# A change to a kernel

A Trainium2 kernel in raw Bass. Each change is traced through the code before it is run; then its result is given, and at the end why.

## The inputs

From the reference program:

~~~python
D_MODEL = 2048
BATCH = 1
SEQ = 256
DEPTH = 1
PLE_DIM = 256
CHUNK = 128
SGU_GROUPS = 8
SGU_GROUP_DIM = 128
SGU_WIDTH = SGU_GROUPS * SGU_GROUP_DIM
SB_HEADS = 8
SB_HEAD_DIM = 128
SB_WIDTH = SB_HEADS * SB_HEAD_DIM
Q_BLOCK = 128
FFN_HIDDEN = ((8 * D_MODEL + 3 * 256 - 1) // (3 * 256)) * 256
EPS = 1e-6
IN_COLS = 2 * SGU_WIDTH + 3 * SB_WIDTH + 2 * D_MODEL
N_MEM = 256
D_MIX = D_MODEL
D_CONV = 3 * D_MIX // 8
D_POOL = 3 * D_MIX // 8
D_XATT = D_MIX // 4
CONV_HEAD_DIM = 128
CONV_HEADS = D_CONV // CONV_HEAD_DIM
CONV_WIDTH = 3
POOL_WINDOWS = (2, 4, 8, 16)
POOL_GROUPS = len(POOL_WINDOWS)
POOL_GROUP_DIM = D_POOL // POOL_GROUPS
XATT_HEADS = 4
XATT_HEAD_DIM = D_XATT // XATT_HEADS
D_FF = ((8 * D_MODEL // 3 + 255) // 256) * 256
FFN_CONV_WIDTH = 3
D_IN = 3 * D_CONV + D_POOL + D_XATT
_drawn_inputs = setup_inputs
def setup_inputs(seed=0):
    out = dict(first_inputs(seed))
    for name, value in second_inputs(seed + 1).items():
        if name != "x":
            out[name + "_2"] = value
    return out
def setup_inputs(seed=0):
    import zlib
    import numpy as np
    out = dict(_drawn_inputs(seed))
    spreads = {}
    factors = {'sgu_norm_g': 4.246,
     'q_norm_g': 6.023,
     'k_norm_g': 6.213,
     'ple_norm_g': 6.022,
     'g_mem_2': 8.0,
     'pool_scale_2': 8.798,
     'ffn_conv_b_2': 26.861,
     'g_ffn_2': 5.13}
    for name, (base, spread) in spreads.items():
        noise = np.random.default_rng([zlib.crc32(name.encode()), seed]).standard_normal(out[name].shape)
        drawn = base * np.exp(spread * noise) if base else spread * noise
        out[name] = __import__('jax').numpy.asarray(drawn.astype(out[name].dtype))
    for name, factor in factors.items():
        out[name] = (out[name] * factor).astype(out[name].dtype)
    return out
~~~

## The kernel

This version passes the check below. Parts that the changes do not touch are left out, as marked.

~~~python
from contextlib import ExitStack
import numpy as np
import concourse.bass as bass
from concourse import mybir
P = 128
T = 256
D = 2048
FF = 5632
KF = FF // P
# ... lines 10 to 16 stand in the diff
F32 = mybir.dt.float32
FR = mybir.dt.float32r
AX_X = mybir.AxisListType.X
GAINS = (
    ("attn", 16), ("gq", 1), ("gk", 1), ("sgu", 8), ("ffn", 16), ("ple", 16), ("mix", 16), ("mem", 16),
    ("ffn2", 16), ("conv", 18), ("pscale", 6), ("fconv", 264), ("fbias", 88),
    ("inv", 6), ("m4", 6), ("m8", 6), ("m16", 6), ("inv16", 96),
)
COL = {}
for _name, _n in GAINS:
    COL[_name] = sum(n for _, n in GAINS[:len(COL)])
NCONST = sum(n for _, n in GAINS)
POOL_TILES = ((0, 0), (0, 1), (1, 0), (1, 1), (1, 2), (2, 1), (2, 2))
MIX_ORDER = (12, 14, 0, 6, 8, 10, 2, 4)
class Queue:
    def __init__(self, sem):
        self.sem = sem
# ... lines 34 to 36 left out
    def wait(self, tokens):
        for token in tokens:
            if token is None:
                continue
            if isinstance(token, list):
                self.wait(token)
                continue
            sem, value = token
            if self.waited.get(sem.name, 0) < value:
                self.waited[sem.name] = value
                self.ops.append(lambda e, s=sem, v=value: e.wait_ge(s, v))
    def do(self, fn, *tokens):
        self.wait(tokens)
        self.n += 1
        self.ops.append(lambda e: fn(e).then_inc(self.sem, 1))
        return (self.sem, self.n)
    def plain(self, fn, *tokens):
        self.wait(tokens)
        self.ops.append(fn)
# ... lines 56 to 58 left out
class Loads:
    def __init__(self, queue):
        self.queue = queue
        self.count = {}
    def load(self, sem, dst, src, *tokens):
        self.count[sem.name] = self.count.get(sem.name, 0) + 16
        self.queue.plain(lambda e: e.dma_start(dst, src).then_inc(sem, 16), *tokens)
        return (sem, self.count[sem.name])
class Parts:
    def __init__(self, hi, lo, n):
        self.hi = hi
        self.lo = lo
        self.ready = [None] * n
class Chunk:
    def __init__(self, kind, after):
        self.kind = kind
        self.after = after
        self.drained = []
        self.last = None
        self.done = None
def two_block_kernel(nc, t, out):
    with ExitStack() as ctx:
        def sem(name):
            return ctx.enter_context(nc.semaphore(name))
# ... lines 83 to 105 left out
        raw = view("raw", [P, RAW, G], o_raw)
        wh = view("wh", [P, RING, G], o_wh, FR)
        wl = view("wl", [P, RING, G], o_wl, FR)
        X = view("X", [P, 2, D], o_x)
        cst = view("cst", [P, NCONST + 1], o_c)
# ... lines 111 to 119 left out
        YQ = Y.rearrange("p (q g c j) -> p q g c j", q=4, g=2, c=4)
        ZT = Z.rearrange("p (a g c j) -> p c g a j", a=4, g=2, c=4)
        ZA = Z.rearrange("p (a e) -> p a e", a=4)
        TA = tmp[:, 0:1024]
        ST = TA.rearrange("p (b c) -> p b c", b=2)
        TB = tmp[:, 1024:2048]
        strict = mats[:, 2, :]
        SUMS = stat[:, 0:8].rearrange("p (b n) -> p b n", b=2)
# ... lines 128 to 131 left out
        RT = small[:, 0:2]
        RTM = small[:, 2:4]
        SS = small[:, 4:20]
        gqs = cst[:, NCONST:NCONST + 1]
        one = stat[:, 40:41]
        vt = small[:, 20:22]
        wt = small[:, 22:24]
# ... lines 139 to 146 left out
        h1 = parts("h1", o_a, o_a + 16384, 16)
# ... lines 148 to 150 left out
        K = 1024
# ... lines 152 to 156 left out
        XT = view("XT", [P, 16, T], o_b + 32 * K)
# ... lines 158 to 169 left out
        act1 = parts("act1", o_b, o_b + 44 * K, KF)
        act2 = parts("act2", o_b, o_b + 44 * K, KF)
        x3g = parts("x3g", o_b, o_b + 16 * K, 16)
        MR = view("MR", [P, 16, T], o_b + 32 * K)
        mix = parts("mix", o_b + 32 * K, o_b + 48 * K, 16)
        mg = parts("mg", o_b + 48 * K, o_b + 64 * K, 16)
        PR = view("PR", [P, 2, T], o_b + 80 * K)
        pp = parts("pp", o_b + 82 * K, o_b + 84 * K, 2)
        Z1 = view("Z1", [P, 10, T], o_b + 64 * K)
        KX = view("KX", [P, 4, T], o_a + 28 * K)
        VX = view("VX", [P, 2, 512], o_b + 80 * K)
        Z2 = view("Z2", [P, 12, T], o_a)
        pool = parts("pool", o_a + 16384, o_a + 16384 + 6 * K, 6)
# ... lines 183 to 188 stand in the diff
        s_turn = [sem(f"s_turn{i}") for i in range(4)]
        s_rows = [sem(f"s_rows{i}") for i in range(2)]
        rows_out = nc.dram_tensor("rows", (2, P, 1024), F32, kind="Internal").ap()
        sp = Queue(sem("s_sp"))
        pe = Queue(sem("s_pe"))
        act = Queue(sem("s_act"))
# ... lines 195 to 200 stand in the diff
        granules = []
        todo = {}
        def at(step, fn):
            todo.setdefault(step, []).append(fn)
        def gemm_chunk(src, kind, operand, order, after=None, index=0, bank=None, between=()):
            chunk = Chunk(kind, after)
            if bank is None:
                chunk.before = chunks[-2] if len(chunks) > 1 else None
                chunk.bank = 2 * (len(chunks) % 2)
                chunks.append(chunk)
            else:
                chunk.bank = bank
                chunk.before = None
            for i, k0 in enumerate(order):
                for fn in (f for j, f in between if j == i):
                    fn()
                granules.append((chunk, src[index, i], operand, k0, i == 0, i == len(order) - 1))
            chunk.last = len(granules) - 1
            if after is not None:
                at(chunk.last + RING, lambda s=chunk.last + RING: after(s, chunk))
# ... lines 221 to 223 left out
        def banks(chunk):
            b = chunk.bank
            return ps[:, b, :], ps[:, b + 1, :]
        def fold(sq, first, *tokens):
            k = dve.do(lambda e: e.tensor_tensor(sq[:, 0:512], sq[:, 0:512], sq[:, 512:1024], ALU.add), *tokens)
            if first:
                return dve.do(lambda e: e.tensor_tensor(part[:], sq[:, 0:T], sq[:, T:2 * T], ALU.add), k,
                              part_tok.get("pe"), part_tok.get("inv"))
            k = dve.do(lambda e: e.tensor_tensor(sq[:, 0:T], sq[:, 0:T], sq[:, T:2 * T], ALU.add), k)
            return dve.do(lambda e: e.tensor_tensor(part[:], part[:], sq[:, 0:T], ALU.add), k)
        def norm_sum(p_tok, norm):
            for b in range(2):
                norm["sum"] = pe.do(lambda e, b=b: e.matmul(ps[:, 6, b:b + 1], part[:, b * P:(b + 1) * P],
                                                            one, start=True, stop=True), p_tok, bank_free[6])
            part_tok["pe"] = norm["sum"]
        def norm_end(step, norm):
            rt = norm["rt"]
            def root():
                v = dve.do(lambda e: e.tensor_scalar(vt, ps[:, 6, 0:2], 1.0 / D, EPS, ALU.mult, ALU.add), norm["sum"])
                bank_free[6] = v
                norm["v"] = act.do(lambda e: e.activation(rt, vt, ACT.Sqrt), v)
            def invert():
                norm["tok"] = inverse(rt, vt, wt, norm["v"])
# ... lines 247 to 249 left out
        def squares(n, tok, norm):
            for b in range(2):
                norm["sq"] = act.do(lambda e, b=b: e.activation(TB[:, 512 * b:512 * b + 512],
                                                                X[:, b, 512 * n:512 * n + 512], ACT.Square,
                                                                accum_out=SUMS[:, b, n:n + 1]),
                                    tok, part_tok.get("tb"))
            part_tok["tb"] = norm["sq"]
        def rows_root(norm):
            k = dve.do(lambda e: e.tensor_reduce(vt, SUMS, AX_X, ALU.add), norm["sq"])
            v = dve.do(lambda e: e.tensor_scalar(vt, vt, 1.0 / D, EPS, ALU.mult, ALU.add), k)
            norm["v"] = act.do(lambda e: e.activation(norm["rt"], vt, ACT.Sqrt), v)
        def rows_invert(norm):
            norm["tok"] = inverse(norm["rt"], vt, wt, norm["v"])
        def inverse(r, v, w, *tokens):
            return newton(r, v, w, dve.do(lambda e: e.reciprocal(r, r), *tokens))
# ... lines 265 to 268 left out
        def spread(step, j, src, src_tok, gname, dest, free, norm, gap=4):
            got = {}
            def first():
                got["hi"] = []
                for c in range(4 * j, 4 * j + 4):
                    got["hi"].append(act.do(lambda e, c=c: e.activation(dest.hi[:, c, :], src[:, c, :], ACT.Copy,
                                                                        scale=gain(gname, c)), src_tok(), free()))
# ... lines 276 to 297 left out
        def turn(src, *tokens):
            n = turned["n"]
            turned["n"] += 1
            for b in range(2):
                done = dve.do(lambda e, b=b: e.transpose(YQ[:, :, b].rearrange("p q c j -> p c q j"),
# ... lines 303 to 312 left out
        def split_turned(dest, c, tok):
            for h in range(2):
                hi_, lo_ = (tiles(x[:, c:c + 4, :])[:, :, h] for x in (dest.hi, dest.lo))
                hi = act.do(lambda e, o=hi_, h=h: e.copy(o, ZT[:, :, h]), tok)
                lo = dve.do(lambda e, o=lo_, i=hi_, h=h: e.tensor_tensor(o, ZT[:, :, h], i.bitcast(F32), ALU.subtract), hi)
# ... lines 318 to 320 left out
        def turn_now(src, tok, bk):
            for c in range(4):
                for b in range(2):
                    at_ = (c % 2) * T + b * P
                    done = pe.do(lambda e, c=c, b=b, at_=at_: e.transpose(
                        ps[:, bk + c // 2, at_:at_ + P], src[:, b, c * P:(c + 1) * P], ident[:]),
                        tok, bank_free[bk], bank_free[bk + 1], got_mats["ident"])
            return done
        def turned_tile(bk, c):
            return ps[:, bk + c // 2, (c % 2) * T:(c % 2 + 1) * T]
        def tiles(x):
            return x.rearrange("p c (g a j) -> p c g a j", g=2, a=4)
        def unfold(s, n, tok, gname, dest, free, norm):
            g = {}
            xs = X[:, :, 512 * n:512 * n + 512]
            soon = n == 3 and norm is not norm4
            def a():
                squares(n, tok, norm)
                if not soon:
                    g["t"] = turn(xs, tok)
            def b():
                if soon:
                    g["t"] = turn_now(xs, tok, 6)
                for i in range(4):
                    c = 4 * n + i
                    src = turned_tile(6, i) if soon else ZT[:, i:i + 1]
                    as_src = (lambda v, c=c: v[:, c, :]) if soon else (lambda v, c=c: tiles(v[:, c:c + 1, :]))
                    hi = act.do(lambda e, c=c, s=src, f=as_src: e.activation(f(dest.hi), s, ACT.Copy, scale=gain(gname, c)),
                                g["t"], free())
                    if soon and i % 2 == 0:
                        first = (c, src, as_src)
                        continue
                    for c, src, as_src in ((first, (c, src, as_src)) if soon else ((c, src, as_src),)):
                        for h in range(1 if soon else 2):
                            half = (lambda v: v) if soon else (lambda v, h=h: v[:, 0, h])
                            dest.ready[c] = dve.do(lambda e, c=c, s=src, f=as_src, h=half: e.scalar_tensor_tensor(
                                h(f(dest.lo)), h(s), gain(gname, c), h(f(dest.hi).bitcast(F32)), ALU.mult, ALU.subtract),
                                hi)
                if soon:
                    bank_free[6] = bank_free[7] = [hi, dest.ready[c]]
                else:
                    turned["z"] = [hi, dest.ready[c]]
            at(s + 1, a)
            at(s + (3 if soon else 8), b)
            if n == 3:
                at(s + 3, lambda: rows_root(norm))
                at(s + 4, lambda: rows_invert(norm))
        def residual(gname, dest, norm, free, n):
            def after(s, chunk):
                tok = [dve.do(lambda e, b=b: e.tensor_tensor(
                    X[:, b, 512 * n:512 * n + 512], banks(chunk)[b], X[:, b, 512 * n:512 * n + 512], ALU.add),
                    chunk.done, got_mats["x"]) for b in range(2)]
                chunk.drained = list(tok)
                unfold(s, n, tok, gname, dest, free, norm)
            return after
        st_tok = {}
        norm1 = {"rt": RT}
        norm2 = {"rt": RT}
        norm3 = {"rt": RT}
        norm4 = {"rt": RT}
        normm = {"rt": RTM}
# ... lines 382 to 413 stand in the diff
            def a():
                g["sq"] = act.do(lambda e: e.activation(sq, XT[:, 4 * j:4 * j + 4, :].rearrange("p k t -> p (k t)"),
                                                        ACT.Square), t_x[2 * j + 1], sq_tok.get(j - 2))
            def b():
                sq_tok[j] = part_tok["tb"] = fold(sq, j == 0, g["sq"], sq_tok.get(j - 1))
            at(7 + j, a)
            at(8 + j, b)
            if j == 3:
                at(13, lambda: norm_sum(sq_tok[3], norm1))
                norm_end(14, norm1)
        def constants():
            act.wait([got_mats["cst"]])
            dve.wait([got_mats["cst"]])
            got_mats["mats"] = act.do(lambda e: e.copy(mats_r[:], mats_in[:]), got_mats["raw"])
            got_mats["gq"] = dve.do(lambda e: e.tensor_scalar(gqs, gain("gq", 0), float(P) ** -0.5, None, ALU.mult))
# ... lines 429 to 432 left out
        def after_vsgu(n):
            def after(s, chunk):
                sl = slice(512 * n, 512 * n + 512)
# ... lines 436 to 438 left out
                def z():
                    for b in range(2):
                        tok.append(act.do(lambda e, b=b: e.activation(VS[:, b, sl], banks(chunk)[b],
                                                                      ACT.Gelu_apprx_tanh, scale=RT[:, b:b + 1]),
                                          chunk.done, norm1["tok"]))
# ... lines 444 to 447 left out
                def a():
                    g["sq"] = act.do(lambda e: e.activation(TA.rearrange("p (b c) -> p b c", b=2), VS[:, :, sl],
                                                            ACT.Square), tok)
                def b():
                    k = dve.do(lambda e: e.tensor_reduce(ss, TA.rearrange("p (g c) -> p g c", c=P), AX_X, ALU.add),
                               g["sq"])
                    g["s"] = dve.do(lambda e: e.tensor_scalar(sv, ss, 1.0 / P, EPS, ALU.mult, ALU.add), k)
                def c():
                    g["v"] = act.do(lambda e: e.activation(ss, sv, ACT.Sqrt), g["s"])
                def d():
                    g["r"] = inverse(ss, sv, SW[:, 0:8], g["v"])
                    for b in range(2):
                        v = VS[:, b, sl].rearrange("p (g c) -> p g c", c=P)
                        vs_tok[n] = dve.do(lambda e, b=b, v=v: e.tensor_tensor(
                            v, v, ss[:, 4 * b:4 * b + 4].unsqueeze(2).broadcast_to([P, 4, P]), ALU.mult), g["r"], tok)
# ... lines 463 to 466 left out
            return after
        vs_tok = {}
        u_tok = {}
        def after_u(n):
            def after(s, chunk):
                rows = rows1[n]
                g = {}
                def a():
                    g["u"] = [act.do(lambda e, b=b: e.activation(rows[:, b, :], banks(chunk)[b], ACT.Gelu_apprx_tanh,
                                                                 scale=RT[:, b:b + 1]), chunk.done, norm1["tok"])
                              for b in range(2)]
                    chunk.drained = g["u"]
                def b():
                    g["t"] = turn(rows, g["u"])
                    rows_tok[n] = turned["rows"]
# ... lines 482 to 502 left out
            def a():
                for i in range(2):
                    for b in range(2):
                        gg = 2 * q + i
                        g["mm"] = pe.do(lambda e, i=i, b=b, gg=gg: e.matmul(
                            ps[:, bk, i * T + b * P:i * T + b * P + P], VS[:, b, gg * P:(gg + 1) * P], WS[:, gg, :],
                            start=True, stop=True), vs_tok[q // 2], got_mats["wsm"], bank_free[bk])
            def b():
                g["y"] = []
                for i in range(2):
                    gg = 2 * q + i
                    m = TA[:, i * T:(i + 1) * T].rearrange("p (b t) -> p b t", b=2)
                    tok = dve.do(lambda e, i=i, gg=gg, m=m: e.scalar_tensor_tensor(
                        m, ps[:, bk, i * T:(i + 1) * T].rearrange("p (b t) -> p b t", b=2), gain("sgu", gg),
                        BS[:, gg, :].unsqueeze(1).broadcast_to([P, 2, P]), ALU.mult, ALU.add), g["mm"])
                    bank_free[bk] = tok
                    g["y"].append(dve.do(lambda e, i=i, gg=gg: e.tensor_tensor(U[:, gg, :], U[:, gg, :],
                                                                               TA[:, i * T:(i + 1) * T], ALU.mult),
                                         tok, u_tok[q // 2]))
# ... lines 522 to 531 left out
        def after_qk(dst, g_ap, n):
            def after(s, chunk):
                rows = rows1[n]
                g = {}
                def a():
                    g["sq"] = [act.do(lambda e, b=b: e.activation(TB[:, 512 * b:512 * b + 512], banks(chunk)[b],
                                                                  ACT.Square, scale=RT[:, b:b + 1]),
                                      chunk.done, part_tok["tb"]) for b in range(2)]
                def b():
                    k = dve.do(lambda e: e.tensor_reduce(HS, TB.rearrange("p (g c) -> p g c", c=P), AX_X, ALU.add), g["sq"])
                    part_tok["tb"] = k
                    g["s"] = dve.do(lambda e: e.tensor_scalar(HV, HS, 1.0 / P, EPS, ALU.mult, ALU.add), k)
# ... lines 544 to 572 left out
        def after_va(n):
            def after(s, chunk):
                sl = slice(512 * n, 512 * n + 512)
                tok = [act.do(lambda e, b=b: e.activation(VA[:, b, sl], banks(chunk)[b], ACT.Copy,
                                                          scale=RT[:, b:b + 1]), chunk.done) for b in range(2)]
# ... lines 578 to 581 left out
        def after_gate(n):
            def after(s, chunk):
# ... lines 584 to 604 left out
        def head(step, h):
# ... lines 606 to 632 left out
                g["lo"] = dve.do(lambda e: e.tensor_tensor(TL[:], LM, TH[:].bitcast(F32), ALU.subtract), g["hi"])
            def f3():
                pe.wait([g["lo"], bank_free[5]])
# ... lines 636 to 665 left out
        def after_ua(n):
            def after(s, chunk):
# ... lines 668 to 671 left out
        def after_ub(n):
            def after(s, chunk):
# ... lines 674 to 679 left out
                def a():
                    g["t"] = turn(ST, m)
                    st_tok["free"] = turned["rows"]
                def now():
                    done = st_tok["free"] = turn_now(ST, m, 6)
# ... lines 685 to 692 left out
                def b():
                    split_turned(merged, 4 * n, g["t"])
# ... lines 695 to 706 left out
        def after_ffn1(n):
            def after(s, chunk):
                g = {}
                h0 = T * (n % 2)
                def z():
                    g["s"] = [act.do(lambda e, b=b: e.activation(ST[:, b, h0:h0 + T], banks(chunk)[b][:, 0:T], ACT.Silu,
                                                                 scale=RT[:, b:b + 1]),
# ... lines 714 to 718 left out
                def a():
                    g["t"] = turn(ST, g["m"])
                    st_tok["free"] = turned["rows"]
                def b():
                    split_turned(act1, 2 * n - 2, g["t"])
# ... lines 724 to 747 left out
        def after_pgate(n):
            def after(s, chunk):
# ... lines 750 to 755 left out
        def after_ple(n):
            def after(s, chunk):
                def a():
                    tok = [dve.do(lambda e, b=b: e.tensor_tensor(ST[:, b, :], banks(chunk)[b], ST[:, b, :], ALU.mult),
                                  chunk.done, gate_tok[n]) for b in range(2)]
                    chunk.drained = list(tok)
                    bank_free[4] = bank_free[5] = tok
                    xs = X[:, :, 512 * n:512 * n + 512]
                    xt = st_tok["free"] = dve.do(lambda e: e.tensor_tensor(xs, xs, ST, ALU.add), tok)
                    unfold(s, n, xt, "mix", x3g, lambda: out1.done, norm4)
# ... lines 766 to 772 left out
        def after_z(name, uses, scale, norm):
            def after(s, chunk):
                g = {}
                def a():
                    g["st"] = stage_rows(chunk, rows2, scale, norm["tok"], rows2_tok.get("free"))
                def b():
                    g["t"] = turn(rows2, g["st"])
                    rows2_tok["free"] = turned["rows"]
# ... lines 781 to 800 left out
                def now():
                    done = rows2_tok["free"] = turn_now(rows2, g["st"], 6)
# ... lines 803 to 818 left out
        def after_vx(s, chunk):
            kv_tok["v"] = [act.do(lambda e, b=b: e.activation(VX[:, b, :], banks(chunk)[b], ACT.Copy,
                                                              scale=RTM[:, b:b + 1]), chunk.done, normm["tok"])
# ... lines 822 to 833 left out
        def xhead(step, h):
# ... lines 835 to 842 left out
            def f1():
# ... lines 844 to 846 left out
                for b in range(2):
                    g["e"] = act.do(lambda e, b=b: e.activation(pr[:, b * T:(b + 1) * T], ps[:, 4, b * T:(b + 1) * T],
                                                                ACT.Exp, bias=nb[:, b:b + 1], scale=SC,
                                                                accum_out=sums[:, b:b + 1]),
# ... lines 851 to 887 left out
        def pool_tile(step, i):
# ... lines 889 to 891 left out
            def a():
                k0 = dve.do(lambda e: e.tensor_tensor(W1[:, 1:], v[:, 1:], v[:, 0:T - 1], ALU.add),
                            z_tok[1], z_tok[2], part_tok["tb"], pt_tok.get(i - 1))
                g["k"] = [k0, dve.do(lambda e: e.tensor_copy(W1[:, 0:1], v[:, 0:1]))]
                g["at"] = (W1, W2, 2)
                widen(flags[:1])
            def widen(which):
                for f in which:
                    src, dst, sh = g["at"]
# ... lines 901 to 913 left out
            def b():
                g["hi"] = act.do(lambda e: e.copy(pool.hi[:, i, :], v), g["v"], kv_last.done)
# ... lines 916 to 927 left out
            def a():
                g["o"] = act.do(lambda e: e.activation(CW[:, j, :], CU[:, j, :], ACT.Copy, scale=gain("conv", 12 + j)),
                                conv_tok[j])
            def b():
                o = dve.do(lambda e: e.scalar_tensor_tensor(CW[:, j, 1:], CU[:, j, 0:T - 1], gain("conv", 6 + j),
                                                            CW[:, j, 1:], ALU.mult, ALU.add), g["o"])
                conv_tok[j] = dve.do(lambda e: e.scalar_tensor_tensor(CW[:, j, 2:], CU[:, j, 0:T - 2], gain("conv", j),
                                                                      CW[:, j, 2:], ALU.mult, ALU.add), o)
# ... lines 936 to 939 left out
            def a():
                g["hi"] = act.do(lambda e: e.copy(mix.hi[:, j:j + 2, :], CU[:, j:j + 2, :]), conv_tok[j])
            def b():
                mix.ready[j] = mix.ready[j + 1] = dve.do(lambda e: e.tensor_tensor(
                    mix.lo[:, j:j + 2, :], CU[:, j:j + 2, :], mix.hi[:, j:j + 2, :].bitcast(F32), ALU.subtract), g["hi"])
# ... lines 945 to 955 left out
        def after_pool(q):
            def after(s, chunk):
# ... lines 958 to 967 left out
                chunk.drained = [mix.ready[6 + 3 * q + 2]]
# ... lines 969 to 973 left out
        for n in range(4):
            gemm_chunk(t["w_out"], "N", mix, MIX_ORDER, residual("ffn2", x4g, norm5, lambda: None, n), n,
                       between=((2, lambda: pool_product(1)),) if n == 0 else ())
        def after_ffn2(n):
            def after(s, chunk):
                bk = 4 + 2 * (n % 2)
                F = ps[:, bk:bk + 2, :].rearrange("p b (k t) -> p (b k) t", k=2)
                C = TB.rearrange("p (k t) -> p k t", k=4)
                g = {}
                def z():
                    g["st"] = stage_rows(chunk, ST, RT, norm5["tok"], st_tok.get("free"))
# ... lines 985 to 987 left out
                lo = act2.lo[:, 2 * n:2 * n + 2, :].rearrange("p k t -> p (k t)")
                def a():
                    g["c"] = [act.do(lambda e, c=c: e.activation(C[:, c, :], F[:, c, :], ACT.Identity,
                                                                 scale=gain("fconv", 176 + 4 * n + c),
                                                                 bias=gain("fbias", 4 * n + c)), g["t"], part_tok["tb"])
                              for c in range(4)]
                def b():
                    g["o"] = []
                    for c in range(4):
                        o = dve.do(lambda e, c=c: e.scalar_tensor_tensor(
                            C[:, c, 1:], F[:, c, 0:T - 1], gain("fconv", 88 + 4 * n + c), C[:, c, 1:],
                            ALU.mult, ALU.add), g["c"][c])
                        g["o"].append(o)
                    for c in range(4):
                        g["o"][c] = dve.do(lambda e, c=c: e.scalar_tensor_tensor(
                            C[:, c, 2:], F[:, c, 0:T - 2], gain("fconv", 4 * n + c), C[:, c, 2:],
                            ALU.mult, ALU.add), g["o"][c])
                    bank_free[bk] = bank_free[bk + 1] = [g["c"], g["o"]]
                def c_():
                    g["s"] = act.do(lambda e: e.activation(TB[:, 0:512], TB[:, 0:512], ACT.Silu), g["o"])
                def d():
                    g["m"] = dve.do(lambda e: e.tensor_tensor(TB[:, 0:512], TB[:, 0:512], TB[:, 512:1024], ALU.mult),
                                    g["s"])
                def f():
                    g["hi"] = act.do(lambda e: e.copy(hi, TB[:, 0:512]), g["m"])
                def h():
                    tk = dve.do(lambda e: e.tensor_tensor(lo, TB[:, 0:512], hi.bitcast(F32), ALU.subtract), g["hi"])
                    act2.ready[2 * n] = act2.ready[2 * n + 1] = tk
                    part_tok["tb"] = tk
                z()
                at(s + 2, y)
                for i, fn in enumerate((a, b, c_, d, f, h)):
                    at(s + 2 + i, fn)
            return after
        for n in range(22):
            last_up = gemm_chunk(t["w_up2"], "N", x4g, pairs16, after_ffn2(n), n)
        fin = {}
        def load_gf():
            fin["gf"] = loads.load(s_gf, GF[:], t["gfin"].partition_broadcast(P), last_up.done)
        at(len(granules) + RING, load_gf)
        def store(b, c0, c1, tok):
            fin["out"] = loads.load(s_out, out[:, b, c0:c1], X[:, b, c0:c1], tok)
        def after_down(n):
# ... lines 1031 to 1071 stand in the diff
        lo_tok = [None] * total
        pe_tok = [None] * total
# ... lines 1074 to 1081 stand in the diff
            need = [lo_tok[i]]
            if first and chunk.before is not None:
                assert chunk.before.drained
                need.append(chunk.before.drained)
            if chunk.bank >= 4:
                need += [x for x in (bank_free[chunk.bank], bank_free[chunk.bank + 1]) if x is not None]
            if chunk.kind == "P":
# ... lines 1089 to 1102 stand in the diff
                    w_lo = wl[:, r, 512 * a:512 * a + 512]
                    x_hi = operand.hi[:, k, b * P:(b + 1) * P]
                    x_lo = operand.lo[:, k, b * P:(b + 1) * P]
                    start = first and a == 0
                    stop = last and a == 1
                    mms += [(bk[b], x_hi, w_hi, start, False), (bk[b], x_hi, w_lo, False, False),
                            (bk[b], x_lo, w_hi, False, stop)]
            else:
                opened = set()
                for n, (k, c, wi) in enumerate(tiles):
                    dst = bk[c // 2][:, (c % 2) * T:(c % 2 + 1) * T]
                    w_hi = wh[:, r, P * wi:P * wi + P]
                    w_lo = wl[:, r, P * wi:P * wi + P]
                    start = first and c // 2 not in opened
                    opened.add(c // 2)
# ... lines 1118 to 1130 stand in the diff
        def load_rows(q):
            got_mats["x"] = loads.load(s_x, X[:, :, 512 * q:512 * q + 512], t["x"][:, :, 512 * q:512 * q + 512])
        def load_constants():
# ... lines 1134 to 1140 stand in the diff
        beside = {6: lambda: load_x(6), 7: lambda: load_x(7), 8: load_constants, 16: load_sgu}
        for q in range(4):
            beside[100 + 10 * q] = lambda q=q: load_rows(q)
# ... lines 1144 to 1156 stand in the diff
                hi = act.do(lambda e, r=r, slot=slot: e.copy(wh[:, r, :], raw[:, slot, :]), in_tok[s], free)
                lo_tok[s] = dve.do(lambda e, r=r, slot=slot: e.tensor_tensor(
                    wl[:, r, :], raw[:, slot, :], wh[:, r, :].bitcast(F32), ALU.subtract), hi)
            if s < total:
                if s + RAW in beside:
                    beside[s + RAW]()
                if s + RAW < total:
                    fetch(s + RAW)
            while s in todo:
# ... lines 1166 to 1173 stand in the diff
        def _(e):
            sp.run(e)
        @block.scalar
        def _(e):
            act.run(e)
        @block.vector
        def _(e):
            dve.run(e)
        @block.gpsimd
        def _(e):
            gp.run(e)
        @block.tensor
        def _(e):
# ... lines 1187 to 1189 left out
def stream(w, order=None):
    k, n = w.shape
    v = w.reshape(k // 256, 2, P, n // 512, 512).transpose(3, 0, 2, 1, 4)
    if order is not None:
        v = v[:, list(order)]
# ... lines 1195 to 1200 left out
def kernel(**inputs):
# ... lines 1202 to 1216 left out
    for q in range(2):
        for wi, (a, c) in enumerate(POOL_TILES):
            for g in range(2):
                r0, r1 = max(P * a, 192 * g), min(P * a + P, 192 * g + 192)
                c0, c1 = max(P * c, 192 * g), min(P * c + P, 192 * g + 192)
                if r0 < r1 and c0 < c1:
                    pool[q, 0, r0 - P * a:r1 - P * a, P * wi + c0 - P * c:P * wi + c1 - P * c] = \
                        pw[2 * q + g, r0 - 192 * g:r1 - 192 * g, c0 - 192 * g:c1 - 192 * g]
    window = np.repeat(np.array([2, 4, 8, 16]), 192).reshape(6, P)
    count = np.minimum(np.arange(16)[None, None, :] + 1.0, window[:, :, None])
    cst = np.concatenate([
# ... lines 1228 to 1237 left out
        "xt": tiles_of(i["x"][0]), "p": tiles_of(i["p"][0, 0]), "mem": tiles_of(i["mem_2"][0]),
# ... lines 1239 to 1257 left out
~~~

## The check

Each version is built for the chip and then run in the instruction-level simulator with its race detector on. The run must end, and the outputs must be finite and agree with the reference within bounds. A version can fail by a data race, a semaphore race, a deadlock, NaN or inf, wrong values, a read of memory that it has not written, or a refusal by the build. The simulator fills memory that was never written with NaN and refuses most reads of bytes that still belong to an earlier tile. The race detector takes semaphore waits and drains, with what follows from them, as order. Queue order serves between TensorE's matmuls and transposes, except in the row-tile case below; on another engine it does not order a compute instruction's write after an earlier compute instruction's read, whatever the distance. It also counts as data races, when nothing orders them, two engines on one PSUM bank and 32-partition quadrant, reads included; two matmuls from different row tiles of one tiling mode into one bank and quadrant; and two Pool instructions in which different Q7 cores both read or both write the same 16 partitions, the cores being counted from each operand's start partition. A wait on an engine's compute instruction covers its earlier compute instructions. Most reads of SBUF or PSUM bytes last written under another tensor's name are refused, padding included.

## Change 1, to the kernel above

~~~diff
--- before.py
+++ after.py
@@ -10,7 +10,8 @@
 EPS = 1e-6
 RAW = 4
 RING = 4
-WARM = 16
+WARM = 12
+HALVED = 3
 G = 1024
 ALU = mybir.AluOpType
 ACT = mybir.ActivationFunctionType
@@ -183,6 +184,7 @@
         rows2 = view("rows2", [P, 2, 512], o_b + 84 * K)
         GF = view("GF", [P, D], o_a)
         s_slot = [sem(f"s_slot{i}") for i in range(RAW)]
+        s_half = [sem(f"s_half{i}") for i in range(HALVED)]
         s_in = [sem(f"s_in{i}") for i in range(8)]
         s_attn, s_cst, s_mats, s_misc, s_late, s_mem, s_out, s_ident, s_x, s_gf = (sem(n) for n in (
             "s_attn", "s_cst", "s_mats", "s_misc", "s_late", "s_mem", "s_out", "s_ident", "s_x", "s_gf"))
@@ -195,6 +197,7 @@
         dve = Queue(sem("s_dve"))
         gp = Queue(sem("s_gp"))
         loads = Loads(sp)
+        early = Loads(act)
         moves = Loads(gp)
         def gain(name, i):
             return cst[:, COL[name] + i:COL[name] + i + 1]
@@ -382,32 +385,25 @@
         norm5 = {"rt": RT}
         norm6 = {"rt": RT}
         LSET = "natural_log_exp_and_others"
+        t_attn = early.load(s_attn, cst[:, 0:16], t["cst"][:, 0:16])
+        t_x = [early.load(s_in[0], XT[:, 0:2, :], t["xt"][:, 0:2, :])]
         act.plain(lambda e: e.preload_act_table_set("gelu_apprx_tanh_and_others"))
         t_zero = dve.do(lambda e: e.memset(warm[:], 0.0))
         t_one = dve.do(lambda e: e.memset(one, 1.0))
         pe.wait([t_zero, t_one])
         for i in range(WARM):
             pe.plain(lambda e: e.matmul(ps[:, 0, 0:P], warm[:], warm[:], start=True, stop=True))
-        t_attn = loads.load(s_attn, cst[:, 0:16], t["cst"][:, 0:16])
-        t_x = []
         def load_x(j):
             t_x.append(loads.load(s_in[j], XT[:, 2 * j:2 * j + 2, :], t["xt"][:, 2 * j:2 * j + 2, :]))
         got_mats = {}
         act.wait([t_attn])
         dve.wait([t_attn])
-        def first_x(j):
-            g = {}
-            def a():
-                for c in (2 * j, 2 * j + 1):
-                    g[c] = act.do(lambda e, c=c: e.activation(h1.hi[:, c, :], XT[:, c, :], ACT.Copy,
-                                                              scale=gain("attn", c)), t_x[j])
-                for c in (2 * j, 2 * j + 1):
-                    h1.ready[c] = dve.do(lambda e, c=c: e.scalar_tensor_tensor(
-                        h1.lo[:, c, :], XT[:, c, :], gain("attn", c), h1.hi[:, c, :].bitcast(F32),
-                        ALU.mult, ALU.subtract), g[c])
-            at(j, a)
-        for j in range(8):
-            first_x(j)
+        def first_x(c):
+            hi = act.do(lambda e: e.activation(h1.hi[:, c, :], XT[:, c, :], ACT.Copy, scale=gain("attn", c)), t_x[c // 2])
+            h1.ready[c] = dve.do(lambda e: e.scalar_tensor_tensor(
+                h1.lo[:, c, :], XT[:, c, :], gain("attn", c), h1.hi[:, c, :].bitcast(F32), ALU.mult, ALU.subtract), hi)
+        for c in range(2 * HALVED, 16):
+            at(c // 2, lambda c=c: first_x(c))
         def first_sum(j):
             sq = TB if j % 2 == 0 else TA
             g = {}
@@ -1031,41 +1027,41 @@
             def after(s, chunk):
                 sl = slice(512 * n, 512 * n + 512)
                 tok = [dve.do(lambda e, b=b: e.tensor_tensor(X[:, b, sl], banks(chunk)[b], X[:, b, sl], ALU.add),
-                              (chunk.half, chunk.done)[b]) for b in range(2)]
+                              chunk.done) for b in range(2)]
                 chunk.drained = list(tok)
-                if n < 3:
-                    def a():
-                        squares(n, tok, norm6)
-                    def b():
-                        fin[n] = dve.do(lambda e: e.tensor_tensor(
-                            X[:, :, sl], X[:, :, sl], GF[:, sl].unsqueeze(1).broadcast_to([P, 2, 512]), ALU.mult),
-                            norm6["sq"], fin["gf"])
-                    at(s + 1, a)
-                    at(s + 2, b)
-                    if n == 2:
-                        at(s + 3, lambda: act.plain(lambda e: e.preload_act_table_set("sqrt_and_others")))
-                    return
-                sq = [act.do(lambda e, b=b: e.activation(TB[:, 512 * b:512 * b + 512], X[:, b, sl], ACT.Square,
-                                                         accum_out=SUMS[:, b, n:n + 1]), tok[b]) for b in range(2)]
-                norm6["sq"] = sq[1]
-                gained = dve.do(lambda e: e.tensor_tensor(X[:, 0, sl], X[:, 0, sl], GF[:, sl], ALU.mult), sq[0])
-                rows_root(norm6)
-                rows_invert(norm6)
-                def by_dve(b, c0, c1):
-                    store(b, c0, c1, dve.do(lambda e: e.tensor_scalar(X[:, b, c0:c1], X[:, b, c0:c1], RT[:, b:b + 1], None,
-                                                                      ALU.mult), norm6["tok"], gained, fin[2]))
-                def by_act(b, c0, c1):
-                    store(b, c0, c1, act.do(lambda e: e.activation(X[:, b, c0:c1], X[:, b, c0:c1], ACT.Copy,
-                                                                   scale=RT[:, b:b + 1]), norm6["tok"], fin[2]))
-                by_dve(0, 1536, 2048)
-                by_act(0, 0, 512)
-                by_dve(0, 512, 1536)
-                by_act(1, 0, 1024)
-                store(1, 1536, 2048, dve.do(lambda e: e.scalar_tensor_tensor(
-                    X[:, 1, sl], X[:, 1, sl], RT[:, 1:2], GF[:, sl], ALU.mult, ALU.mult), norm6["tok"]))
-                by_dve(1, 1024, 1536)
+                def a():
+                    squares(n, tok, norm6)
+                def b():
+                    fin[n] = dve.do(lambda e: e.tensor_tensor(
+                        X[:, :, sl], X[:, :, sl], GF[:, sl].unsqueeze(1).broadcast_to([P, 2, 512]), ALU.mult),
+                        norm6["sq"], fin["gf"])
+                at(s + 1, a)
+                at(s + 2, b)
+                if n == 2:
+                    at(s + 3, lambda: act.plain(lambda e: e.preload_act_table_set("sqrt_and_others")))
+            def last(s, chunk):
+                sl = slice(1536, 2048)
+                for b in range(2):
+                    finish_rows(b, sl, dve.do(lambda e, b=b: e.tensor_tensor(
+                        X[:, b, sl], banks(chunk)[b], X[:, b, sl], ALU.add), (chunk.half, chunk.done)[b]))
                 sp.wait([fin["out"]])
-            return after
+            return after if n < 3 else last
+        def finish_rows(b, sl, tok):
+            v, w, r = vt[:, b:b + 1], wt[:, b:b + 1], RT[:, b:b + 1]
+            sq = act.do(lambda e: e.activation(TB[:, 512 * b:512 * b + 512], X[:, b, sl], ACT.Square,
+                                               accum_out=SUMS[:, b, 3:4]), tok)
+            k = dve.do(lambda e: e.tensor_reduce(v, SUMS[:, b, :], AX_X, ALU.add), sq)
+            k = dve.do(lambda e: e.tensor_scalar(v, v, 1.0 / D, EPS, ALU.mult, ALU.add), k)
+            done = inverse(r, v, w, act.do(lambda e: e.activation(r, v, ACT.Sqrt), k))
+            def by_act(c0, c1):
+                store(b, c0, c1, act.do(lambda e: e.activation(X[:, b, c0:c1], X[:, b, c0:c1], ACT.Copy, scale=r),
+                                        done, fin[2]))
+            store(b, 1024, 1536, dve.do(lambda e: e.tensor_scalar(X[:, b, 1024:1536], X[:, b, 1024:1536], r, None,
+                                                                  ALU.mult), done, fin[2]))
+            by_act(0, 512)
+            store(b, 1536, 2048, dve.do(lambda e: e.scalar_tensor_tensor(X[:, b, sl], X[:, b, sl], r, GF[:, sl],
+                                                                         ALU.mult, ALU.mult), done))
+            by_act(512, 1024)
         for n in range(4):
             gemm_chunk(t["w_down"], "N", act2, pairs44, after_down(n), n)
         total = len(granules)
@@ -1074,8 +1070,12 @@
         in_tok = [None] * total
         def fetch(i):
             slot = i % RAW
+            if i < HALVED:
+                in_tok[i] = [loads.load((s_half, s_slot)[a][slot], raw[:, slot, 512 * a:512 * a + 512],
+                                        granules[i][1][:, 512 * a:512 * a + 512]) for a in range(2)]
+                return
             in_tok[i] = loads.load(s_slot[slot], raw[:, slot, :], granules[i][1], lo_tok[i - RAW] if i >= RAW else None)
-        def multiply(i):
+        def multiply(i, order=((0, 0), (0, 1), (1, 0), (1, 1))):
             chunk, _, operand, k0, first, last = granules[i]
             r = i % RING
             bk = banks(chunk)
@@ -1089,14 +1089,15 @@
                 tiles = [(k0 + a, c, wi) for wi, (a, c) in enumerate(POOL_TILES)]
             else:
                 tiles = [(k0 + a, c, 4 * a + c) for a in range(2) for c in range(4)]
-            need += [operand.ready[k] for k in sorted({k for k, _, _ in tiles})]
+            if i < HALVED:
+                halves = [(lo_tok[i][a], operand.ready[k0 + a]) for a in range(2)]
+                need = []
+            else:
+                need += [operand.ready[k] for k in sorted({k for k, _, _ in tiles})]
             assert all(x is not None for x in need)
             pe.wait(need)
             mms = []
             if chunk.kind == "N":
-                order = [(a, b) for a in range(2) for b in range(2)]
-                if last:
-                    order.sort(key=lambda ab: ab[1])
                 for a, b in order:
                     k = k0 + a
                     w_hi = wh[:, r, 512 * a:512 * a + 512]
@@ -1118,13 +1119,12 @@
                     stop = last and all(c2 != c for _, c2, _ in tiles[n + 1:])
                     mms += [(dst, w_hi, operand.hi[:, k, :], start, False), (dst, w_hi, operand.lo[:, k, :], False, False),
                             (dst, w_lo, operand.hi[:, k, :], False, stop)]
-            for dst, lhs, rhs, start, stop in mms[:-1]:
+            for n, (dst, lhs, rhs, start, stop) in enumerate(mms[:-1]):
+                if i < HALVED and n % 6 == 0:
+                    pe.wait(halves[n // 6])
                 def one(e, a=(dst, lhs, rhs), s=start, p=stop):
                     return e.matmul(*a, start=s, stop=p, skip_group_check=True)
-                if stop and chunk.kind == "N":
-                    chunk.half = pe.do(one)
-                else:
-                    pe.plain(one)
+                pe.plain(one)
             dst, lhs, rhs, start, stop = mms[-1]
             pe_tok[i] = pe.do(lambda e: e.matmul(dst, lhs, rhs, start=start, stop=stop, skip_group_check=True))
             chunk.done = pe_tok[i]
@@ -1134,7 +1134,8 @@
             got_mats["cst"] = loads.load(s_cst, cst[:, 16:NCONST], t["cst"][:, 16:NCONST])
             got_mats["raw"] = loads.load(s_mats, mats_in[:], t["mats"])
         for i in range(RAW):
-            load_x(i)
+            if i > 0:
+                load_x(i)
             fetch(i)
         for i in range(RAW, 6):
             load_x(i)
@@ -1144,13 +1145,14 @@
         steps = max(max(todo) + 1, total + RING)
         s = 0
         while s < steps or todo:
-            if s == 0:
-                for fn in todo.pop(0):
-                    fn()
-                for c in (slice(0, 512), slice(512, 1024)):
-                    hi = act.do(lambda e, c=c: e.copy(wh[:, 0, c], raw[:, 0, c]), in_tok[0])
-                    lo_tok[0] = dve.do(lambda e, c=c: e.tensor_tensor(
-                        wl[:, 0, c], raw[:, 0, c], wh[:, 0, c].bitcast(F32), ALU.subtract), hi)
+            if s < HALVED:
+                lo_tok[s] = []
+                for a in range(2):
+                    first_x(2 * s + a)
+                    c = slice(512 * a, 512 * a + 512)
+                    hi = act.do(lambda e, s=s, c=c: e.copy(wh[:, s, c], raw[:, s, c]), in_tok[s][a])
+                    lo_tok[s].append(dve.do(lambda e, s=s, c=c: e.tensor_tensor(
+                        wl[:, s, c], raw[:, s, c], wh[:, s, c].bitcast(F32), ALU.subtract), hi))
             elif s < total:
                 free = pe_tok[s - RING] if s >= RING else None
                 r, slot = s % RING, s % RAW
@@ -1166,8 +1168,14 @@
                 for fn in todo.pop(s):
                     fn()
             assert not any(k <= s for k in todo)
-            if 0 <= s - RING + 1 < total:
+            if 0 <= s - RING + 1 < total - RING:
                 multiply(s - RING + 1)
+            if s - RING + 1 == total - 1:
+                for b in range(2):
+                    for i in range(total - RING, total):
+                        multiply(i, ((0, b), (1, b)))
+                    if b == 0:
+                        granules[total - 1][0].half = pe_tok[total - 1]
             s += 1
         block = ctx.enter_context(nc.Block())
         @block.sync
~~~

### Trace

1. The diff, hunk by hunk.
 - `WARM` goes from 16 to 12, and `HALVED = 3` is new.
 - Three semaphores `s_half` are added.
 - `early = Loads(act)` issues DMAs from the ScalarE queue.
 - `t_attn` and the first `XT` pair move to `early`. `first_x` now handles one tile, and tiles 6 to 15 stay scheduled at `c // 2`.
 - `after_down` keeps n = 0..2. n = 3 becomes `last` with per-row-block `finish_rows`, touching X, TB, SUMS, `vt`, `wt`, RT and GF.
 - `fetch` splits granules 0..2 into two DMAs.
 - `multiply` takes an order, and waits per half for i < 3.
 - The sort of the last granule and the general `chunk.half` go.
 - `load_x(0)` leaves the startup loop.
 - Steps 0..2 cast by half.
 - The last four granules are multiplied at one step, b = 0 first.

2. Early loads. Does moving them leave a double count or a wrong index? `t_x` begins as a list holding the `s_in[0]` token, and `if i > 0: load_x(i)` then appends pairs 1, 2, 3, followed by 4 and 5. Pairs 6 and 7 come from `beside` at s = 2 and 3. So `t_x[j]` is pair j. `s_in[0]` and `s_attn` are each incremented once, by 16, and `act.wait([t_attn])` waits for 16. ScalarE waits on DMAs that it issued itself earlier in its own queue, so there is no cycle. A DMA issued from ScalarE is HWDGE, which is legal for a plain copy.

3. `fetch` for i < 3. Slot 0 gets cols 0:512 on `s_half[0]` and 512:1024 on `s_slot[0]`, 16 each. Could two DMAs in flight share a semaphore? They sit on different ones, as the Trainium skill advises when it gives each in-flight buffer its own semaphore. `fetch(4)` reuses slot 0 and waits for `lo_tok[0]`, now a list of two tokens. `Queue.wait` recurses on lists: `if isinstance(token, list)`. Both subtractions follow copies that waited for both halves, so `s_slot[0]` stands at 16 before it is raised to 32. Slot 3 is loaded whole, as before.

4. Steps 0..2. At s = 0, a = 0: `first_x(0)` waits `t_x[0]`, the copy into `wh[:, 0, 0:512]` waits `in_tok[0][0]`, and the subtraction waits the copy. a = 1 does tile 1 and cols 512:1024. At s = 2, tiles 4 and 5 use `t_x[2]`, already in the list. The lambdas bind `s=s, c=c`, and `first_x` has `c` as its parameter. Step 3 runs the ordinary branch, then `todo[3]` gives tiles 6 and 7. The old `todo.pop(0)` is gone, and the printed lines put no `first_x` at step 0. Does ScalarE's first sum still cover its pair's even load? It waits only `t_x[2 * j + 1]`, but ScalarE already waited for `t_x[2 * j]` in `first_x`.

5. `multiply(0)` runs at s = 3. `halves[a] = (lo_tok[0][a], operand.ready[k0 + a])`. The default order gives twelve matmuls: n = 0..5 use a = 0 and n = 6..11 use a = 1. Waits come at n = 0 and n = 6, inside `mms[:-1]` (n = 0..10), and matmul 11 lies behind them. Is `ready` set? `h1.ready[0..7]` exist by then; `multiply(1)` and `(2)` come later still. The call that fixes the first chunk's `order` is left out; with ascending pairs, as step s making tiles 2s and 2s + 1 implies, the entries are non-None. `need = []` drops nothing the first chunk needs: it uses banks 0 and 1 and `chunk.before` is None. The warm matmuls write bank 0 on TensorE itself, where queue order serves. `multiply(3)` at s = 6 waits `lo_tok[3]` and ready 6 and 7.

6. Deferred tail. `multiply(total - 5)` is at s = total - 2, and nothing is multiplied at total - 1 .. total + 1. Does a cast overwrite a live ring slot, or wait for a token not yet made? The last cast, at s = total - 1, takes `pe_tok[total - 5]`, set one step earlier. Four ring slots hold exactly granules total - 4 .. total - 1. At s = total + 2 the b = 0 pass and then the b = 1 pass run. Each down chunk has 22 granules, so all four belong to the last chunk. None is `first`, so no start flag clears the bank; both banks were started in that chunk's first granule. `stop` comes on the last granule with a = 1, once per bank.

7. `half` is `pe_tok[total - 1]` after the b = 0 pass, and the b = 1 pass overwrites `pe_tok[total - 1]` and sets `chunk.done`. `last` is queued at chunk.last + RING = total + 3, after both exist. The loop reaches it, since `steps` is at least total + 4. DVE reads the first bank after `chunk.half` while TensorE writes the second: different banks, so no collision. All first-bank matmuls precede `half`. In other chunks `half` is no longer set; its only printed reader is `last`.

8. `finish_rows`, order of TB and SUMS. TB was last written by `squares` for n = 2 on ScalarE, and the new Square does not wait for `part_tok["tb"]`. Is that unordered? `fin[2]` on DVE waits `norm6["sq"]`, the residual add follows on DVE, and Square waits that add's token, which covers DVE's earlier instructions. `SUMS[:, b, 3:4]` was read by norm5's reduce on DVE, also earlier than that add. The new reduce waits `sq`, which covers ScalarE's writes of columns 0..2.

9. `vt`, `wt`, RT. Same-engine write after read is not ordered by queue on DVE. Norm5's reads of `vt` precede the add; add → Square → reduce is a chain of waits through ScalarE, so the reduce is behind them. RT's earlier ScalarE readers precede Square; Sqrt waits `k`, which waits Square. b = 1 uses column 1 of each and does not touch b = 0's columns. `newton`'s lines are left out, yet it already serves 2 and 8 columns. The reduce [P, 4] to [P, 1] is an ordinary free-axis reduction.

10. Final products. Cols 0:512 and 512:1024 go on ScalarE, 1024:1536 and 1536:2048 on DVE, for each b: all 2048. Is each gained first? `fin[2]` covers `fin[0]` and `fin[1]`, earlier on DVE; the last quarter multiplies by GF directly, DVE having waited `fin["gf"]` in n = 0. The write of `X[:, b, sl]` over Square's read is behind `done`. Each store waits its own producer, and `sp.wait([fin["out"]])` comes after the last store, at the full count of `s_out`.

11. Deadlock. SP issues stores in emission order: DVE, ScalarE, DVE, ScalarE for b = 0, then b = 1. DVE's b = 1 add waits only TensorE's `done`, and TensorE waits for casts already issued. No cycle.

12. Weighing. No fault follows from the printed lines. The riskiest access is DVE's read of the last chunk's first bank during the b = 1 pass; it is closed by `granules[total - 1][0].half = pe_tok[total - 1]` taken between passes. What remains open lies in omitted lines: the first chunk's order and `newton`. The forecast is a pass.

Verdict before the run: it passes the check (chance of passing: 88 in 100).

### Result

The version passed the check. It also gave the right result on a Trainium2 chip.

## Why change 1 passed

A near version failed with a semaphore race:

~~~text
SemaphoreRace: Activation (I-1923) waits for semaphore $100 s_slot0 >= 16, which can be met by SP (I-117) (incremented it to 16) and also by SP (I-118) (incremented it to 32): on hardware the wait may pass after either.
~~~

From that version to this one:

~~~diff
--- before.py
+++ after.py
@@ -185,4 +185,5 @@
         GF = view("GF", [P, D], o_a)
         s_slot = [sem(f"s_slot{i}") for i in range(RAW)]
+        s_half = [sem(f"s_half{i}") for i in range(HALVED)]
         s_in = [sem(f"s_in{i}") for i in range(8)]
         s_attn, s_cst, s_mats, s_misc, s_late, s_mem, s_out, s_ident, s_x, s_gf = (sem(n) for n in (
@@ -1071,5 +1072,5 @@
             slot = i % RAW
             if i < HALVED:
-                in_tok[i] = [loads.load(s_slot[slot], raw[:, slot, 512 * a:512 * a + 512],
+                in_tok[i] = [loads.load((s_half, s_slot)[a][slot], raw[:, slot, 512 * a:512 * a + 512],
                                         granules[i][1][:, 512 * a:512 * a + 512]) for a in range(2)]
                 return
~~~

The easiest place to break is the startup `fetch`. For i < `HALVED` each granule arrives as two DMAs that SP issues with no wait between them, and ScalarE copies the first half as soon as `in_tok[s][0]` is met.

The line that keeps this right is `loads.load((s_half, s_slot)[a][slot], ...)`: half 0 raises `s_half[slot]` to 16 and half 1 raises `s_slot[slot]` to 16, so each wait has a single source.

In the near version both halves used `s_slot[slot]`. The message shows ScalarE waiting for `s_slot0 >= 16` while I-117 raises it to 16 and I-118 to 32. The Trainium skill gives the rule: a DMA posts its 16 as separate engine completions, so the second DMA's early ones can fill the first one's count. It asks for one semaphore per in-flight buffer. The message states the same hazard for hardware.

The later reuse of `s_slot[0]` is safe because `fetch(4)` passes `lo_tok[0]`, both of whose subtractions follow copies that waited for both halves. In the tail, `half` is taken after the b = 0 pass, so DVE's read of that bank follows all its matmuls while TensorE writes the other bank.

The trace in hindsight. The forecast was right. Step 3 decided it: it asks whether two DMAs in flight share a semaphore, and closes that with the split over `s_half` and `s_slot` and with the list in `lo_tok[0]`. The near version's run failed exactly there. Steps 5 and 9 rested on left-out lines, the first chunk's order and the body of `newton`; the pass settles both for this version in the simulator, and the chip gave the right result.

To carry over. When a load is split into several DMAs so that a consumer can start on the first part, check that each part still in flight has its own semaphore, and that a reused one is raised again only after each wait on its earlier count has been met, or after the increments that this wait counts.
